# A change to a kernel

A Trainium2 kernel in Tile. Each change is traced through the code before it is run; then its result is given, and at the end why.

## The inputs

From the reference program:

~~~python
D_MODEL = 1024
BATCH = 1
SEQ = 256
DEPTH = 2
RWKV_HEADS = 8
RWKV_HEAD_DIM = 64
RWKV_WIDTH = RWKV_HEADS * RWKV_HEAD_DIM
DECAY_LORA = 64
ICLR_LORA = 64
GATE_LORA = 128
RWKV_GN_EPS = 64e-5
RWKV_COLS = 3 * RWKV_WIDTH + DECAY_LORA + ICLR_LORA + GATE_LORA
RWKV_SPLITS = (RWKV_WIDTH, 2 * RWKV_WIDTH, 3 * RWKV_WIDTH, 3 * RWKV_WIDTH + DECAY_LORA, 3 * RWKV_WIDTH + DECAY_LORA + ICLR_LORA)
NSA_Q_HEADS = 8
NSA_KV_HEADS = 2
NSA_GROUP = NSA_Q_HEADS // NSA_KV_HEADS
NSA_HEAD_DIM = 64
NSA_WIDTH = NSA_Q_HEADS * NSA_HEAD_DIM
CMP_STRIDE = 16
CMP_BLOCK = 2 * CMP_STRIDE
CMP_HIDDEN = 256
SEL_BLOCK = 64
SEL_TOPK = 16
WINDOW = 512
Q_BLOCK = 128
FORCE_SCORE = 1e4
NEG_INF = -1e30
ROPE_THETA = 500000.0
ROPE_DIM = NSA_HEAD_DIM // 4
KV_COLS = 6 * NSA_KV_HEADS * NSA_HEAD_DIM
NSA_GATE_COLS = 3 * NSA_Q_HEADS
MERGE_COLS = 2 * D_MODEL
IN_COLS = RWKV_COLS + NSA_WIDTH + KV_COLS + NSA_GATE_COLS + MERGE_COLS
N_EXPERTS = 16
N_GROUPS = 4
TOP_K = 2
D_EXPERT = 512
~~~

The reference program's inputs, by name, type and shape:

~~~text
x: float32 [1, 256, 1024]
c: float32 [1, 1024]
w_ada: float32 [2, 1024, 6144]
b_ada: float32 [2, 6144]
norm_g: float32 [2, 2, 1024]
w_in: float32 [2, 1024, 5144]
b_in: float32 [2, 5144]
rwkv_mu: float32 [2, 1792]
rwkv_w0: float32 [2, 512]
rwkv_w2: float32 [2, 64, 512]
rwkv_a0: float32 [2, 512]
rwkv_a2: float32 [2, 64, 512]
rwkv_g2: float32 [2, 128, 512]
rwkv_k_k: float32 [2, 512]
rwkv_k_a: float32 [2, 512]
rwkv_r_k: float32 [2, 8, 64]
rwkv_gn_g: float32 [2, 512]
rwkv_gn_b: float32 [2, 512]
qk_norm_g: float32 [2, 4, 64]
cmp_pos: float32 [2, 2, 32, 64]
cmp_w1: float32 [2, 2, 2048, 256]
cmp_w2: float32 [2, 2, 256, 64]
w_up_rwkv: float32 [2, 512, 1024]
w_up_nsa: float32 [2, 512, 1024]
w_out: float32 [2, 1024, 1024]
router_w: float32 [1024, 16]
router_b: float32 [16]
exp_w_gate: float32 [2, 16, 1024, 512]
exp_w_up: float32 [2, 16, 1024, 512]
exp_w_down: float32 [2, 16, 512, 1024]
~~~

## The kernel

This version passes the check below. Parts that the changes do not touch are left out, as marked.

~~~python
import itertools
import math
from contextlib import ExitStack, contextmanager
import numpy as np
import concourse.bass as bass
import concourse.tile as tile
from concourse import mybir
from concourse._compat import with_exitstack
F32 = mybir.dt.float32
F32R = mybir.dt.float32r
I32 = mybir.dt.int32
AF = mybir.ActivationFunctionType
ALU = mybir.AluOpType
AX = mybir.AxisListType
T = 256
D = 1024
# ... lines 17 to 25 stand in the diff
K = dict(mlo=0, olo=0, at='a', pt='a', ss='v', ch=0, kp='v', bon='p', al='v', ysq='p', ya='p', yc='v', tha='p', ar='p', m='v', rsq='a', rope='p', ps=(2, 2, 2, 1, 1), mab=(0, 0, 0))
MS, MP, MQ = K["mab"]
XB = 4
SQV = 0
DUM = 0
RA_N, RB_N, RC_N, RE_N = 3, 5, 7, 2
NEG = -1e30
TINY = float(np.finfo(np.float32).tiny)
DEC = 0.5 * math.exp(-0.5)
GELU_C = math.sqrt(2.0 / math.pi)
MAGIC = float(0x5F3759DF)
# ... lines 37 to 44 stand in the diff
R_B, R_G = 0, 1304
NR = 1304 + 256
M_WA, M_G2, M_C2, M_CP, M_WG = 0, 512, 1024, 1280, 1312
NM = 1312 + 192
def _rope(pos):
    inv = np.power(np.float32(500000.0), -np.arange(8, dtype=np.float32) * np.float32(2.0) / np.float32(16))
    ang = pos.astype(np.float32)[:, None] * inv[None, :].astype(np.float32)
    return np.cos(ang).astype(np.float32), np.sin(ang).astype(np.float32)
def _constants():
    m_, c = np.zeros((128, NC), np.float32), np.zeros((128, NR_), np.float32)
    p = np.arange(128)
    m_[:, C_ID:C_ID + 128] = np.eye(128)
    c[:, C_B64:C_B64 + 128] = p[:, None] // 64 == p[None, :] // 64
    m_[:, C_TRI:C_TRI + 128] = p[:, None] < p[None, :]
    s, t = (p % 64)[:, None], np.arange(64)[None, :]
# ... lines 60 to 62 left out
    c[:, C_AM + 128:C_AM + 256] = np.where(p[None, :] <= p[:, None], 0.0, NEG)
    n = np.arange(16)
    for qt in range(2):
        for g in range(2):
            m = np.full((128, 2, 16), NEG, np.float32)
            ok = (n[None, :] * 16 + 31 <= (qt * 128 + p)[:, None]) & (n[None, :] < 15)
            m[:, g, :] = np.where(ok, 0.0, NEG)
# ... lines 70 to 72 left out
    for i, l in enumerate((8, 16, 32)):
        m = (s // (2 * l) == t // (2 * l)) & ((s // l) % 2 == 0) & ((t // l) % 2 == 1)
        c[:, C_LM + 64 * i:C_LM + 64 * i + 64] = m
    c[:, C_BM:C_BM + 8] = s // 8 == np.arange(8)[None, :]
    c[:, C_DJ:C_DJ + 8] = (p % 8)[:, None] == np.arange(8)[None, :]
# ... lines 78 to 83 stand in the diff
    co, si = _rope(np.arange(16) * 16 + 31)
    c[:32, C_CC:C_CC + 8] = np.tile(co, (2, 1))
    c[:32, C_CS:C_CS + 8] = np.tile(si, (2, 1))
    c[:, C_ST:C_ST + 32] = (p % 32)[:, None] == np.arange(32)[None, :]
    c[:, C_RI] = p >= 31
    c[:, C_RI + 1] = 1.0
    return np.concatenate([m_, c], axis=1)
@with_exitstack
def tile_trunk(ctx: ExitStack, tc: tile.TileContext, a: dict, layers=L, dump=None):
    nc = tc.nc
    ve, ac, po, pe, sp = nc.vector, nc.scalar, nc.gpsimd, nc.tensor, nc.sync
    dump = dump or (lambda *x: None)
    cst = ctx.enter_context(tc.tile_pool(name="cst", bufs=1))
    ringa = ctx.enter_context(tc.tile_pool(name="ringa", bufs=RA_N, reuse_waits="tile"))
    ringd = ctx.enter_context(tc.tile_pool(name="ringd", bufs=1, reuse_waits="tile"))
    lay = ctx.enter_context(tc.tile_pool(name="lay", bufs=1))
    tn = ctx.enter_context(tc.tile_pool(name="tn", bufs=2))
    phase = {}
    def psum_phase(name, **bufs):
# ... lines 103 to 105 left out
        phase["pool"] = phase["stack"].enter_context(
            tc.tile_pool(name="ps" + name, bufs=2, space=bass.MemoryType.PSUM, reuse_waits="tile"))
        phase["bufs"] = bufs
    def ps(tag):
        return phase["pool"].tile([128, 512], F32, name="ps_" + tag, tag=tag, bufs=phase["bufs"][tag])
    C = cst.tile([128, NC], F32, name="C")
    ac.dma_start(C[:, 0:128], a["cst"][:, 0:128])
    ident = C[:, C_ID:C_ID + 128]
    ones = cst.tile([128, 128], F32, name="ones")
    ve.memset(ones, 1.0)
# ... lines 116 to 118 left out
    rw = cst.tile([128, NK * NE + NE], F32, name="rw")
    @contextmanager
    def later(n):
        tc.cur_priority += n
        yield
        tc.cur_priority -= n
    def load(name, *idx, pool=None):
        w = (pool or ringa).tile([128, 2048], F32, name="w", tag="w")
        src = a[name]
        for i in idx:
            src = src[i]
        sp.dma_start(w, src)
        return w
    def rsqrt_n(x, n, pool, parts=128):
        it = pool.tile([128, n], I32, name="rs_i", tag=f"rs_i{n}", bufs=2)[:parts]
        h = pool.tile([128, n], F32, name="rs_h", tag=f"rs_h{n}", bufs=2)[:parts]
        t = pool.tile([128, n], F32, name="rs_t", tag=f"rs_t{n}", bufs=2)[:parts]
        ve.tensor_scalar(it, x.bitcast(I32), 1, None, op0=ALU.logical_shift_right)
# ... lines 137 to 172 left out
        ve.tensor_scalar(cs, cs, 0.5, 0.5, op0=ALU.mult, op1=ALU.add)
# ... lines 174 to 185 left out
        for tt in range(2):
# ... lines 187 to 201 left out
        for tt in range(2):
# ... lines 203 to 211 left out
    def split(hi, lo, x, e=ve):
        ac.activation(hi, x, AF.Copy)
        e.tensor_sub(lo, x, hi.bitcast(F32))
    def split_w(pool, w, e=ve):
        wh, wl = [pool.tile([128, NK, 128], F32R, name=f"w2{i}", tag=f"w2{i}") for i in range(2)]
# ... lines 217 to 223 left out
    persist = {}
# ... lines 225 to 234 left out
    with tc.tile_pool(name="start", bufs=8, reuse_waits="tile") as start:
        csx = start.tile([128, NK, 32], F32, name="csx", tag="csx", bufs=1)
        ve.tensor_copy(csx, bc(cs.unsqueeze(2), [128, NK, 32]))
        part = start.tile([128, 1], F32, name="part", tag="part", bufs=1)
        ve.memset(part, 1.0 / 32)
        for ci in range(4):
            p = ps("mm")
# ... lines 242 to 254 left out
    for l in range(layers):
# ... lines 256 to 261 left out
        hT = lay.tile([128, NK, T + 1], F32, name="hT", tag="hT")
# ... lines 263 to 266 left out
        R = lay.tile([128, NR_], F32, name="R", tag="R")
# ... lines 268 to 288 left out
        win = persist.pop("win", {})
        def wcol(ci, l=l, win=win):
# ... lines 291 to 295 left out
        RP = ExitStack()
        rk3 = RP.enter_context(tc.tile_pool(name=f"ri{l}", bufs=1, reuse_waits="tile", side="right"))
        rk2 = RP.enter_context(tc.tile_pool(name=f"rk{l}", bufs=1, reuse_waits="tile", side="right"))
        RQ = ExitStack()
        rk1 = RQ.enter_context(tc.tile_pool(name=f"rp{l}", bufs=1, reuse_waits="tile"))
        def rt(shape, name, bufs=1, dt=F32):
            return (rk3 if name in ("Xs", "TT", "Tm", "Al") else rk2).tile([128] + shape, dt, name=name, tag=name, bufs=bufs)
        def rp(shape, name, bufs=1, dt=F32):
            return rk1.tile([128] + shape, dt, name=name, tag=name, bufs=bufs)
        def proj(col, j, out):
            ci, o = col
            w = wcol(ci)
            p = ps("mm")
# ... lines 309 to 321 left out
        crow = lay.tile([128, D], F32, name="crow", tag="crow")
        sp.dma_start(crow, a["c"].to_broadcast([128, D]))
        for i in range(4):
            t = rt([4, 64], "Xs", 2).rearrange("p c n -> p (c n)")
            part = crow[:, 256 * i:256 * i + 256]
# ... lines 327 to 335 left out
        ac.activation(sgl, x13, AF.Tanh, scale=0.5)
        ve.tensor_scalar(sgl, sgl, 0.5, 0.5, op0=ALU.mult, op1=ALU.add)
# ... lines 338 to 348 left out
        def channels(p):
            cols = [((2 + 3 * p + i) // 2, 128 * ((2 + 3 * p + i) % 2)) for i in range(3)]
# ... lines 351 to 355 left out
        def prep(p):
# ... lines 357 to 412 left out
            rkp = rp([T], "iG")
# ... lines 414 to 446 left out
        def inverse(p, AR, AT, RB, SC, UV, bkt, GP, gT, bon):
            heads = [slice(64 * h, 64 * h + 64) for h in range(2)]
            def products(p, x, y):
                for c in range(4):
                    for s in heads:
                        pe.matmul(p[s, c * 64:c * 64 + 64], lhsT=x[s, c, :], rhs=y(s, c), start=True, stop=True,
                                  skip_group_check=True)
                return p[:, 0:256].rearrange("p (c n) -> p c n", c=4)
            def turned(x):
                p = products(ps("rw"), x, lambda s, c: ident[s, s])
# ... lines 457 to 467 left out
            pab = ps("rw")
# ... lines 469 to 471 left out
            X = rt([4, 8], "X", 2)
# ... lines 473 to 477 left out
            TT = rt([4, 64], "TT", 2)
# ... lines 479 to 481 left out
            for li in range(3):
                Al = rt([4, 64], "Al", 2)
                ENG[K["al"]].tensor_mul(Al, AT, R[:, C_LM + 64 * li:C_LM + 64 * li + 64].unsqueeze(1).to_broadcast([128, 4, 64]))
                px = products(ps("rw"), Al, lambda s, c: Tm[s, c, :])
                Xs = rt([4, 64], "Xs", 2)
                ac.activation(Xs, px, AF.Copy)
                p2 = products(ps("rw"), Xs, lambda s, c: TT[s, c, :])
                TTn = rt([4, 64], "TT", 2) if li < 2 else TTd
                ve.tensor_sub(TTn, TT, p2)
                TT = TTn
# ... lines 492 to 494 left out
        def chain(p, TTd, AR, AT, RB, SC, UV, bkt, GP, gT, bon):
# ... lines 496 to 498 left out
            for c in range(4):
                for h in range(2):
                    s = slice(64 * h, 64 * h + 64)
                    pe.matmul(pR[s, c * 64:c * 64 + 64], lhsT=SC[:, c, s], rhs=UV[:, c, s], start=(c == 0), stop=(c == 0),
                              skip_group_check=True)
                if c:
                    pe.matmul(pR[:, c * 64:c * 64 + 64], lhsT=AR[:, c, 0:128], rhs=S, start=False, stop=True,
                              skip_group_check=True)
# ... lines 507 to 523 left out
                if c < 3:
                    for h in range(2):
                        s = slice(64 * h, 64 * h + 64)
                        pe.matmul(pS[s, 0:64], lhsT=bkt[:, c, s], rhs=UV[:, c, s], start=True, stop=True,
                                  skip_group_check=True)
# ... lines 529 to 538 left out
                if c:
                    pe.matmul(pY[:, c * 64:c * 64 + 64], lhsT=AR[:, c, 128:256], rhs=S, start=False, stop=True,
                              skip_group_check=True)
# ... lines 542 to 582 left out
        def nt(shape, name, bufs=1, dt=F32, pool=None):
# ... lines 584 to 620 left out
            p = ps("mm")
# ... lines 622 to 624 left out
            p = ps("mm")
# ... lines 626 to 650 left out
            p = ps("mm")
# ... lines 652 to 664 left out
            ph = ps("mm")
# ... lines 666 to 762 left out
        def nt(shape, name, bufs=1, dt=F32):
# ... lines 764 to 802 left out
        for g in range(2):
            E = []
            for qt in range(2):
# ... lines 806 to 811 left out
                    p = ps("rw" if r % 2 else "tr")
# ... lines 813 to 828 left out
                for r in range(4):
                    for b in range(2):
                        if K["ss"] == "a" or (K["ss"] == "x" and b):
                            ac.activation(S_[:, r, b, 0:n], S_[:, r, b, 0:n], AF.Copy, scale=sm_[:, r, b:b + 1])
# ... lines 833 to 836 left out
            for hp in range(2):
# ... lines 838 to 840 left out
                for i in range(2):
                    r = 2 * hp + i
                    PT = PTs[:, 768 * i:768 * i + 768].rearrange("p (b n) -> p b n", b=2)
                    for b in range(2):
                        p = ps("rw" if b else "tr")
                        pe.transpose(p[:, 0:128], E[0][:, r, b, 0:128], ident)
                        pe.transpose(p[:, 128:256], E[1][:, r, b, 0:128], ident)
                        pe.transpose(p[:, 256:384], E[1][:, r, b, 128:256], ident)
# ... lines 849 to 851 left out
                for b in range(2):
                    for i in range(2):
                        pe.matmul(po_[64 * i:64 * i + 64, 0:256], lhsT=VS[:, 0, b, 64 * g:64 * g + 64],
                                  rhs=pts[i][:, b, 0:256], start=(b == 0), stop=False, skip_group_check=True)
                    for i in range(2):
                        pe.matmul(po_[64 * i:64 * i + 64, 128:256], lhsT=VS[:, 1, b, 64 * g:64 * g + 64],
                                  rhs=pts[i][:, b, 256:384], start=False, stop=False, skip_group_check=True)
                for i in range(2):
                    pe.matmul(po_[64 * i:64 * i + 64, 0:256], lhsT=VC[:, 2 * hp + i, :], rhs=PcT[:, g, :],
                              start=False, stop=True, skip_group_check=True)
                ac.activation(ybT[:, 2 * g + hp, :], po_[:, 0:256], AF.Copy)
        dump(f"yb{l}", ybT)
        merges(16, h2)
        while todo:
# ... lines 866 to 869 left out
        E_ = ExitStack()
        ringb = E_.enter_context(tc.tile_pool(name=f"ringb{l}", bufs=RB_N, reuse_waits="tile", side="right"))
        bg = E_.enter_context(tc.tile_pool(name=f"bg{l}", bufs=1, reuse_waits="tile", side="right"))
        U = ExitStack()
        wsp = U.enter_context(tc.tile_pool(name=f"wsu{l}", bufs=2, reuse_waits="tile", side="right"))
        mm_ = U.enter_context(tc.tile_pool(name=f"mm{l}", bufs=1, reuse_waits="tile", side="right"))
        mx_ = P.enter_context(tc.tile_pool(name=f"mx{l}", bufs=1, reuse_waits="tile"))
        y2, m2 = [[p_.tile([128, NK, T], F32R, name=f"{n}2{i}") for i in range(2)] for n, p_ in (("y", mx_), ("m", mm_))]
        ms_ = lay.tile([128, 1024], F32, name="ms_", tag="hT")
        gmh = tn.tile([128, NK], F32, name="gmh", tag="gmh")
# ... lines 880 to 893 stand in the diff
        for j in range(NK):
            p = ps("mm")
            w2 = [wsp.tile([128, NK, 128], F32R, name=f"w2{i}", tag=f"w2{i}") for i in range(2)]
            for i in range(2):
                ks = slice(4 * i, 4 * i + 4)
# ... lines 899 to 901 left out
            ve.scalar_tensor_tensor(m1, mth[:, 2 * j, :], 1.0, p[:, 0:256], op0=ALU.add, op1=ALU.mult)
            ve.scalar_tensor_tensor(m, mth[:, 2 * j + 1, :], 1.0, p[:, 256:512], op0=ALU.add, op1=ALU.mult)
            ENG[K["m"]].tensor_add(m, m, m1)
            split(m2[0][:, j, :], m2[1][:, j, :], m)
# ... lines 906 to 912 stand in the diff
        hs = hb[:, 0:512]
        rwg = hs[:, 0:128].rearrange("p (k e) -> p k e", e=NE)
        ve.tensor_mul(rwg, rw[:, 0:NK * NE].rearrange("p (k e) -> p k e", e=NE), bc(G2.unsqueeze(2), [128, NK, NE]))
        ht = bg.tile([128, 2, D], F32, name="ht", tag="ht")
        pL = ps("rc")
        for d in range(NK):
            pe.matmul(pL[0:16, 64:65], lhsT=rw[:, 16 * d:16 * d + 16], rhs=mod[:, 24 + d:25 + d], start=(d == 0),
                      stop=(d == NK - 1), skip_group_check=True)
        lg = tn.tile([128, 128], F32, name="lg", tag="nt1")
        ve.tensor_copy(lg[0:16], pL[0:16, 64:65].to_broadcast([16, 128]))
        pl = ps("tr")
        pe.transpose(pl[:, 0:16], lg[0:16], ident[0:16, 0:16])
        lb = lay.tile([128, 16], F32, name="lb", tag="lb")
        ac.activation(lb, pl[:, 0:16], AF.Copy)
        ss = tn.tile([128, 2, 4], F32, name="ss", tag="ss")
        for d in range(NK):
            w = wo[d // 2]
            p = ps("mm")
            mm3(p[:, 0:T], split_w(wsp, w[:, :, (d % 2) * 128:(d % 2) * 128 + 128], po if K["olo"] and d % K["olo"] == 2 else ve), m2)
            ve.scalar_tensor_tensor(xT[:, d, :], p[:, 0:T], gmh[:, d:d + 1], xT[:, d, :], op0=ALU.mult, op1=ALU.add)
            if d % 2:
                p = ps("tr")
                for i in range(2):
                    for tt in range(2):
                        pe.transpose(p[:, tt * 256 + i * 128:tt * 256 + i * 128 + 128],
                                     xT[:, d - 1 + i, tt * 128:tt * 128 + 128], ident)
                junk = [tn.tile([128, T], F32, name="nt1", tag="nt1") for _ in range(2)]
# ... lines 940 to 946 left out
                ac.activation(ht[:, :, d * 128 - 128:d * 128 + 128], p.rearrange("p (a n) -> p a n", a=2), AF.Copy)
            for tt in range(2):
                pe.matmul(pL[:, 16 * tt:16 * tt + 16], lhsT=xT[:, d, tt * 128:tt * 128 + 128], rhs=rwg[:, d, :],
                          start=(d == 0 and tt == 0), stop=(d == NK - 1), skip_group_check=True)
# ... lines 951 to 953 left out
        def mt(shape, name, bufs=1, dt=F32):
            return mo.tile([128] + shape, dt, name=name, tag=name, bufs=bufs)
        gfh = mt([NK], "gfh")
        ve.tensor_scalar(gfh, mod[:, 40:48], 0.5, None, op0=ALU.mult)
        ms = tn.tile([128, 2], F32, name="ms", tag="ms")
        ve.tensor_reduce(ms, ss, axis=AX.X, op=ALU.add)
        ve.tensor_scalar(ms, ms, 1.0 / D, 1e-6, op0=ALU.mult, op1=ALU.add)
        rs = rsqrt(ms, 2, tn)
        rs2 = rsqrt(ms, 2, tn)
        sco = mt([2, 16], "sco")
# ... lines 964 to 969 stand in the diff
        g8 = ssc.rearrange("p a (g i) -> p (a g) i", i=4)
        pr6 = hs[:, 160:208].rearrange("p (a b) -> p a b", b=6)
        ve.tensor_add(pr6[:, :, 0:3], g8[:, :, 0:3], g8[:, :, 1:4])
        ve.tensor_add(pr6[:, :, 3:5], g8[:, :, 0:2], g8[:, :, 2:4])
        ve.tensor_add(pr6[:, :, 5:6], g8[:, :, 0:1], g8[:, :, 3:4])
        gs = hs[:, 208:216].rearrange("p (a b) -> p a b", b=4)
        ve.tensor_reduce(gs.rearrange("p a g -> p (a g)"), pr6, axis=AX.X, op=ALU.max)
        hsTs = [hb[:, o:o + 4 * n].rearrange("p (f s) -> p f s", f=4) for o, n in ((512, 128), (1024, 64))]
        scr = hb[:, 512:1024]
        def ranks(x, m, name):
            xi, xj = x.unsqueeze(3).to_broadcast([128, m, 4, 4]), x.unsqueeze(2).to_broadcast([128, m, 4, 4])
            o = 32 * (m - 2)
            gt, eq = [scr[:, o + i * 16 * m:o + (i + 1) * 16 * m].rearrange("p (m i j) -> p m i j", m=m, i=4) for i in range(2)]
            ve.tensor_tensor(gt, xj, xi, op=ALU.is_gt)
            ve.tensor_tensor(eq, xj, xi, op=ALU.is_equal)
            low = C[:, C_LOW:C_LOW + 16].rearrange("p (i j) -> p i j", i=4).unsqueeze(1).to_broadcast([128, m, 4, 4])
            ve.tensor_mul(eq, eq, low)
            ve.tensor_add(gt, gt, eq)
            r = hs[:, 384 + 8 * (m - 2):384 + 8 * (m - 2) + 4 * m].rearrange("p (m i) -> p m i", i=4)
            ve.tensor_reduce(r, gt, axis=AX.X, op=ALU.add)
            return r
        gr = ranks(gs, 2, "g")
        ve.tensor_scalar(gr, gr, 0.0, None, op0=ALU.is_equal)
        er = ranks(g8, 8, "e")
        sel = mt([2, 16], "sel")
        s8 = sel.rearrange("p a (g i) -> p (a g) i", i=4)
        ve.tensor_scalar(s8, er, 1.5, None, op0=ALU.is_lt)
        ve.tensor_mul(s8, s8, gr.rearrange("p a g -> p (a g)").unsqueeze(2).to_broadcast([128, 8, 4]))
        wt = mt([2, 16], "wt")
        ve.tensor_mul(wt, sco, sel)
        wsum = mt([2], "wsum")
# ... lines 1001 to 1078 stand in the diff
                ac.activation(h[:, o], p_g[:, o], AF.Tanh, scale=0.5)
                ve.scalar_tensor_tensor(h[:, o], h[:, o], 1.0, p_g[:, o], op0=ALU.add, op1=ALU.mult)
                ve.scalar_tensor_tensor(h[:, o], p_u[:, o], sw, h[:, o], op0=ALU.mult, op1=ALU.mult)
        def turn(h, parts, hsT):
            for i in range(2):
                p = ps("tr")
                for f in range(2):
                    pe.transpose(p[:, f * parts:f * parts + parts], h[:, 256 * i + f * 128:256 * i + f * 128 + 128],
                                 ident[0:parts, 0:parts])
                ac.activation(hsT[:, 2 * i:2 * i + 2].rearrange("p f s -> p (f s)"), p[:, 0:2 * parts], AF.Copy)
        def scatter(p, cols, pss=None, store=False):
            split(ys[:, 0], ys[:, 1], p)
            for j in range(0, len(cols), 2):
                p = ps("rw")
                for i, (d, o, ohT) in enumerate(cols[j:j + 2]):
                    for n in range(2):
                        pe.matmul(p[:, i * 256:i * 256 + 256], lhsT=ys[:, n, o:o + 128], rhs=ohT, start=(n == 0), stop=(n == 1),
                                  skip_group_check=True)
                for i, (d, o, ohT) in enumerate(cols[j:j + 2]):
                    ve.scalar_tensor_tensor(xT[:, d, :], p[:, i * 256:i * 256 + 256], gfh[:, d:d + 1], xT[:, d, :],
                                            op0=ALU.mult, op1=ALU.add)
                    if store:
# ... lines 1101 to 1192 stand in the diff
                scatter(p2[n], [(d, 128 * (d % 4), ohTs[i % 2]) for d in range(4 * n, 4 * n + 4)], pss,
                        last and l + 1 == layers)
            if pss is not None:
                persist["pr"] = rs_rows(norm_rs(pss))
        E_.close()
        if l + 1 < layers:
            psum_phase(f"A{l + 1}", **dict(zip(("mm", "tr", "rw", "sq", "rc"), K["ps"])))
        dump(f"xo{l}", xT)
    phase["stack"].close()
def _layout(inp):
    f = {k: np.asarray(v) for k, v in inp.items()}
# ... lines 1204 to 1207 left out
    vec, rows, mis, win, cmpw, up, out = [], [], [], [], [], [], []
    for l in range(L):
        b = f["b_in"][l]
        bm = b[3096:].reshape(2, 8, 128).transpose(1, 0, 2).reshape(16, 128)
        vec.append(np.concatenate([
# ... lines 1213 to 1215 left out
            col(f["c"][0], 8)], axis=1))
        rows.append(np.concatenate([b[2304:3072], b[1792:2304], b[3072:3096], f["qk_norm_g"][l].reshape(-1)]))
        w = f["w_in"][l]
        r_, k_, v_ = w[:, 0:512], w[:, 512:1024], w[:, 1024:1536]
        cols = [w[:, 1536:1792]]
        for p in range(4):
            cols += [z[:, p * 128:p * 128 + 128] for z in (r_, k_, v_)]
        cols += [w[:, 2304:3072], w[:, 1792:2304], w[:, 3096:].reshape(D, 2, 8, 128).transpose(0, 2, 1, 3).reshape(D, 2048)]
        win.append(np.concatenate(cols, axis=1).reshape(NK, 128, 20, 256).transpose(2, 1, 0, 3).reshape(20, 128, 2048))
        mis.append(np.concatenate([
            np.concatenate([f["rwkv_w2"][l], f["rwkv_a2"][l]], axis=0), f["rwkv_g2"][l],
            f["cmp_w2"][l].reshape(2, 2, 128, 64).transpose(2, 0, 1, 3).reshape(128, 256),
            f["cmp_pos"][l].reshape(2, 16, 128).transpose(2, 0, 1).reshape(128, 32),
            w[:, 3072:3096].reshape(NK, 128, 24).transpose(1, 0, 2).reshape(128, 192)], axis=1))
        cmpw.append(f["cmp_w1"][l].reshape(2, 2, 8, 128, 256).transpose(0, 1, 3, 2, 4).reshape(2, 2, 128, 2048))
        up.append(np.stack([f[n][l].reshape(4, 128, 2, 512)[:, :, h].transpose(1, 0, 2).reshape(128, 2048)
                            for h in range(2) for n in ("w_up_rwkv", "w_up_nsa")]))
        out.append(f["w_out"][l].reshape(NK, 128, 4, 256).transpose(2, 1, 0, 3).reshape(4, 128, 2048))
    r["vec"], r["row"], r["mis"], r["win"] = (np.stack(z) for z in (vec, rows, mis, win))
    r["cmp"], r["up"], r["out"] = (np.stack(z) for z in (cmpw, up, out))
    r["ada0"] = f["w_ada"][0, :, 0:2048].reshape(2, 4, 128, 4, 512).transpose(3, 0, 2, 1, 4).reshape(4, 2, 128, 2048)
    r["ada"] = f["w_ada"].reshape(L, D, 12, 2, 2, 128).transpose(0, 2, 3, 5, 4, 1).reshape(L, 12, 2, 128, 2048)
    r["c"] = f["c"]
    r["router"] = np.concatenate([f["router_w"].reshape(NK, 128, NE).transpose(1, 0, 2).reshape(128, NK * NE),
                                  np.broadcast_to(f["router_b"], (128, NE))], axis=1)
    r["exp"] = np.stack([f["exp_w_gate"].reshape(L, NE, 2, 4, 128, 512).transpose(0, 1, 2, 4, 3, 5).reshape(L, NE, 2, 128, 2048),
                         f["exp_w_up"].reshape(L, NE, 2, 4, 128, 512).transpose(0, 1, 2, 4, 3, 5).reshape(L, NE, 2, 128, 2048),
                         f["exp_w_down"].reshape(L, NE, 2, 2, 128, D).transpose(0, 1, 2, 4, 3, 5).reshape(L, NE, 2, 128, 2048)],
                        axis=2)
# ... lines 1245 to 1260 left out
~~~

## The check

Each version is built for the chip and then run in the instruction-level simulator with its race detector on. The run must end, and the outputs must be finite and agree with the reference within bounds. A version can fail by a data race, a semaphore race, a deadlock, NaN or inf, wrong values, a read of memory that it has not written, or a refusal by the build. The simulator fills memory that was never written with NaN and refuses most reads of bytes that still belong to an earlier tile. Tile gives a tile its slot at its first write; tiles of one tag take their slots in the order in which the code first writes them, while other ready work may be reordered; a deadlock over slots is found when the kernel is built.

## Change 1, to the kernel above

~~~diff
--- before.py
+++ after.py
@@ -17,9 +17,9 @@
 L = 2
 NK = D // 128
 NE = 16
-NPAIR = NE // 2
-ORDER = (0, 1, 6, 7, 2, 3, 4, 5)
-CAP = 64
+FIRST = (4, 5, 12, 13)
+CAPS = (32,) * 5 + (64,) * 6 + (96,)
+UNITS = (((0, 32), (1, 32), (2, 32), (3, 32)), ((11, 96), (4, 32)), ((5, 64), (6, 64)), ((7, 64), (8, 64)), ((9, 64), (10, 64)))
 LATER = 0
 PW = (2,)
 STEPS = "x0 p0 x1 p1 a i0 a i1 a k c0 a b x2 p2 h0 a i2 a c1 a x3 h1 p3 i3 a a q0 z c2 c3 q1 q2 q3 m6 r"
@@ -37,8 +37,8 @@
 V_ADA, V_NG, V_BIN, V_MU, V_W0, V_A0, V_KK, V_KA, V_RK, V_GNG, V_GNB, V_BM, V_C = (
     0, 48, 64, 78, 92, 96, 100, 104, 108, 112, 116, 120, 136)
 NV = 144
-C_ID, C_TRI, C_IO, C_LOW = 0, 128, 256, 512
-NC = 528
+C_ID, C_TRI, C_IO, C_LOW, C_KEY = 0, 128, 256, 512, 528
+NC = 544
 C_B64, C_SM, C_AM, C_CM, C_B8, C_LM, C_BM, C_DJ, C_RM, C_COS, C_SIN, C_CC, C_CS, C_RI, C_ST = (
     0, 128, 384, 640, 768, 896, 1088, 1096, 1104, 1360, 1376, 1392, 1400, 1408, 1410)
 NR_ = 1442
@@ -78,6 +78,7 @@
     m_[:, C_IO:C_IO + 256] = np.arange(256)[None, :]
     c[:, C_RM:C_RM + 256] = (np.arange(256) % 64 > 0)[None, :]
     m_[:, C_LOW:C_LOW + 16] = (np.arange(4)[None, :] < np.arange(4)[:, None]).reshape(1, 16)
+    m_[:, C_KEY:C_KEY + 16] = np.arange(16) + 16384.0 * np.isin(np.arange(16), FIRST)
     co, si = _rope(np.arange(T))
     c[:, C_COS:C_COS + 16] = co.reshape(2, 128, 8).transpose(1, 0, 2).reshape(128, 16)
     c[:, C_SIN:C_SIN + 16] = si.reshape(2, 128, 8).transpose(1, 0, 2).reshape(128, 16)
@@ -880,14 +881,26 @@
         ve.tensor_scalar(gmh, mod[:, 16:24], 0.5, None, op0=ALU.mult)
         wu = [load("up", l, i, pool=ringb).rearrange("p (k n) -> p k n", k=4) for i in range(4)]
         wo = [load("wout", l, q, pool=ringb).rearrange("p (k n) -> p k n", k=NK) for q in range(4)]
-        chunks = [(2 * q + e, m, r) for q in ORDER for m in range(3) for r in range(2) for e in range(2)]
-        loaded = {}
+        units = [[(FIRST[0], 64), (FIRST[1], 64)], [(FIRST[2], 64), (FIRST[3], 64)]]
+        units += [[(("s", q), n) for q, n in u] for u in UNITS]
+        chunks = [(e, m, r) for u in units for m in range(3) for r in range(2) for e, n in u]
+        loaded, places_, done = {}, {}, [0]
         slots = []
-        def fetch(upto):
-            while len(loaded) < min(upto, len(chunks)):
+        def expert(e):
+            if isinstance(e, int):
+                return e
+            if e not in places_:
+                q = e[1]
+                places_[e] = nc.values_load(order[0:1, q:q + 1], engines=(mybir.EngineType.SP,), min_val=0, max_val=NE - 1)
+            return places_[e]
+        def fetch(n=0):
+            done[0] += n
+            while len(loaded) < min(done[0] + len(slots), len(chunks)):
                 i = len(loaded)
-                c = chunks[i]
-                loaded[c] = load("exp", l, *c, pool=slots[i % len(slots)])
+                e, m, r = chunks[i]
+                w = slots[i % len(slots)].tile([128, 2048], F32, name="w", tag="w")
+                sp.dma_start(w, a["exp"][l, expert(e), m, r])
+                loaded[chunks[i]] = w
         for k in range(4):
             split(y2[0][:, k, :], y2[1][:, k, :], yaT[:, k, :])
             split(y2[0][:, 4 + k, :], y2[1][:, 4 + k, :], ybT[:, k, :])
@@ -906,7 +919,7 @@
         P.close()
         ringc = E_.enter_context(tc.tile_pool(name=f"ringc{l}", bufs=RC_N, reuse_waits="tile"))
         slots += [ringa] * RA_N + [ringd] + [ringc] * RC_N + [ringb] * RB_N
-        fetch(len(slots))
+        fetch()
         G2 = lay.tile([128, NK], F32, name="G2", tag="G2")
         ve.scalar_tensor_tensor(G2, mod[:, 32:40], 1.0, v[:, V_NG + 8:V_NG + 16], op0=ALU.add, op1=ALU.mult)
         hb = lay.tile([128, 1280], F32, name="hb", tag="R")
@@ -964,6 +977,11 @@
         for tt in range(2):
             ve.scalar_tensor_tensor(sco[:, tt], pL[:, 16 * tt:16 * tt + 16], rs[:, tt:tt + 1], lb, op0=ALU.mult, op1=ALU.add)
         ac.activation(sco, sco, AF.Tanh, scale=0.5)
+        hth = mt([2, D], "hth", dt=F32R)
+        htl = lay.tile([128, NK, T + 1], F32R, name="htl", tag="hT").rearrange("p k t -> p (k t)")[:, 0:2 * D].rearrange(
+            "p (a n) -> p a n", a=2)
+        for tt in range(2):
+            ac.activation(hth[:, tt], ht[:, tt], AF.Copy, scale=rs2[:, tt:tt + 1])
         ve.tensor_scalar(sco, sco, 0.5, 0.5, op0=ALU.mult, op1=ALU.add)
         ssc = hs[:, 128:160].rearrange("p (a b) -> p a b", b=16)
         ve.tensor_add(ssc, sco, rw[:, 128:144].unsqueeze(1).to_broadcast([128, 2, 16]))
@@ -1001,78 +1019,81 @@
         ve.tensor_reduce(wsum, wt, axis=AX.X, op=ALU.add)
         ve.reciprocal(wsum, wsum)
         ve.tensor_mul(wt, wt, wsum.unsqueeze(2).to_broadcast([128, 2, 16]))
-        hth = mt([2, D], "hth", dt=F32R)
-        htl = lay.tile([128, NK, T + 1], F32R, name="htl", tag="hT").rearrange("p k t -> p (k t)")[:, 0:2 * D].rearrange(
-            "p (a n) -> p a n", a=2)
-        for tt in range(2):
-            ac.activation(hth[:, tt], ht[:, tt], AF.Copy, scale=rs2[:, tt:tt + 1])
-        ac.activation(ht[:, 0], ht[:, 0], AF.Copy, scale=rs2[:, 0:1])
-        po.tensor_sub(htl[:, 0], ht[:, 0], hth[:, 0].bitcast(F32))
-        ve.scalar_tensor_tensor(htl[:, 1, 0:512], ht[:, 1, 0:512], rs2[:, 1:2], hth[:, 1, 0:512].bitcast(F32), op0=ALU.mult,
-                                op1=ALU.subtract)
-        ac.activation(ht[:, 1, 512:], ht[:, 1, 512:], AF.Copy, scale=rs2[:, 1:2])
-        po.tensor_sub(htl[:, 1, 512:], ht[:, 1, 512:], hth[:, 1, 512:].bitcast(F32))
-        if DUM:
-            pd = ps("rw")
-            for _ in range(DUM):
-                pe.matmul(pd[:, 0:128], lhsT=ones, rhs=ones, start=True, stop=True, skip_group_check=True)
         pC = ps("tr")
         tri = C[:, C_TRI:C_TRI + 128]
         pe.matmul(pC[:, 0:32], lhsT=tri, rhs=sel.rearrange("p a e -> p (a e)"), start=True, stop=False, skip_group_check=True)
         pe.matmul(pC[:, 16:32], lhsT=ones, rhs=sel[:, 0, :], start=False, stop=True, skip_group_check=True)
+        for tt in range(2):
+            ve.scalar_tensor_tensor(htl[:, tt], ht[:, tt], rs2[:, tt:tt + 1], hth[:, tt].bitcast(F32), op0=ALU.mult,
+                                    op1=ALU.subtract)
         both = hs[:, 216:232]
         ve.tensor_add(both, sel[:, 0, :], sel[:, 1, :])
         pe.matmul(pC[:, 32:48], lhsT=ones, rhs=both, start=True, stop=True, skip_group_check=True)
         rkp = mt([2, 16], "rkp")
         ve.scalar_tensor_tensor(rkp, pC[:, 0:32].rearrange("p (a e) -> p a e", a=2), 1.0, sel, op0=ALU.add, op1=ALU.mult)
         ve.tensor_scalar(rkp, rkp, -1.0, None, op0=ALU.add)
-        cmx = hs[:, 232:240]
-        ve.tensor_reduce(cmx, pC[:, 32:48].rearrange("p (q e) -> p q e", e=2), axis=AX.X, op=ALU.max)
-        cni = mt([24], "cni", dt=I32)
-        ve.tensor_copy(cni[:, 0:16], pC[:, 32:48])
-        ve.tensor_copy(cni[:, 16:24], cmx)
-        cnt = [nc.values_load(cni[0:1, 16 + q:17 + q], min_val=0, max_val=T) for q in range(NPAIR)]
+        num = mt([16], "num")
+        ve.tensor_copy(num, pC[:, 32:48])
         psum_phase(f"M{l}", mm=4, tr=2, rw=2)
-        OH = mt([2, 256], "OH", dt=F32R)
-        OWs = [x[:, 0:256].rearrange("p (a e s) -> p a e s", a=2, e=2) for x in (hs, scr)]
-        ohTs, ohTx = [mt([T], f"ohT{i}", dt=F32R) for i in range(2)], OH
+        ohTs = [mt([T], f"ohT{i}", dt=F32R) for i in range(2)]
         sws = [mt([1], f"sw{i}") for i in range(3)]
         ys = lay.tile([128, 2, 512], F32R, name="ys", tag="crow")
         xeA = mt([NK, T], "xeA")
         xeB = bg.tile([128, 2, D], F32, name="xeB", tag="ht").rearrange("p a n -> p (a n)").rearrange("p (k t) -> p k t", k=NK)
         xes = [xeA, xeB]
         iota = C[:, C_IO:C_IO + 256]
-        def gather(xe):
+        def gather(OH, xe, n=T):
             for kq in range(4):
                 p = ps("rw")
                 for k in range(2):
                     kk_ = 2 * kq + k
                     for i, h in enumerate((hth, htl)):
                         for tt in range(2):
-                            pe.matmul(p[:, k * 256:k * 256 + 256], lhsT=h[:, tt, kk_ * 128:kk_ * 128 + 128], rhs=OH[:, tt],
+                            pe.matmul(p[:, k * 256:k * 256 + n], lhsT=h[:, tt, kk_ * 128:kk_ * 128 + 128], rhs=OH[:, tt, 0:n],
                                       start=(i == 0 and tt == 0), stop=(i == 1 and tt == 1), skip_group_check=True)
                 for k in range(2):
                     kk_ = 2 * kq + k
-                    ac.activation(xe[:, kk_, 0:T], p[:, k * 256:k * 256 + 256], AF.Identity, scale=G2[:, kk_:kk_ + 1],
+                    ac.activation(xe[:, kk_, 0:n], p[:, k * 256:k * 256 + n], AF.Identity, scale=G2[:, kk_:kk_ + 1],
                                   bias=mod[:, 24 + kk_:25 + kk_])
-        def gather4(e0, xe):
-            for tt in range(2):
-                ve.tensor_tensor(OH[:, tt].rearrange("p (e s) -> p e s", e=4),
-                                 iota[:, 0:64].unsqueeze(1).to_broadcast([128, 4, 64]),
-                                 rkp[:, tt, e0:e0 + 4].unsqueeze(2).to_broadcast([128, 4, 64]), op=ALU.is_equal)
-            gather(xe)
-        def places(cols, sw, put, OW):
-            for tt in range(2):
-                for i, (e, s0) in enumerate(cols):
-                    ve.tensor_scalar(OW[:, tt, i], iota[:, s0:s0 + 64], rkp[:, tt, e:e + 1], wt[:, tt, e:e + 1],
-                                     op0=ALU.is_equal, op1=ALU.mult)
+        def first(x, i):
+            return x.rearrange("p t (a e) -> p t a e", a=2)[:, :, i, 4:6]
+        def blocks_of(i):
+            if i < 2:
+                return [(first(rkp, i), first(wt, i), 2, 64)]
+            u = UNITS[i - 2]
+            if len({n for _, n in u}) == 1:
+                q, n = u[0]
+                return [(srt[:, 0:2, q:q + len(u)], srt[:, 2:4, q:q + len(u)], len(u), n)]
+            return [(srt[:, 0:2, q:q + 1], srt[:, 2:4, q:q + 1], 1, n) for q, n in u]
+        OHs = {}
+        def pick(us, xe):
+            OH = mt([2, 256], "OH", 1, F32R)
+            o = 0
+            for i in us:
+                OHs[i] = OH[:, :, o:o + 128]
+                for rk, _, m, n in blocks_of(i):
+                    out = OH[:, :, o:o + m * n].rearrange("p t (e s) -> p t e s", e=m)
+                    ve.tensor_tensor(out, iota[:, 0:n].unsqueeze(1).unsqueeze(1).to_broadcast([128, 2, m, n]),
+                                     rk.unsqueeze(3).to_broadcast([128, 2, m, n]), op=ALU.is_equal)
+                    o += m * n
+            gather(OH, xe, o)
+        def spread(OW, sw, put):
             pw = ps("tr")
             for tt in range(2):
-                pe.transpose(pw[:, tt * 128:tt * 128 + 128], OW[:, tt].rearrange("p e s -> p (e s)"), ident)
+                pe.transpose(pw[:, tt * 128:tt * 128 + 128], OW[:, tt], ident)
             if sw is not None:
                 ve.tensor_reduce(sw, pw[:, 0:T], axis=AX.X, op=ALU.add)
             for out, sl in put:
                 ve.tensor_scalar(out, pw[sl, 0:T], 0.0, None, op0=ALU.is_gt)
+        def prepare(i):
+            OW = mt([2, 128], "OW")
+            o = 0
+            for _, w, m, n in blocks_of(i):
+                ve.tensor_mul(OW[:, :, o:o + m * n].rearrange("p t (e s) -> p t e s", e=m),
+                              OHs[i][:, :, o:o + m * n].bitcast(F32).rearrange("p t (e s) -> p t e s", e=m),
+                              w.unsqueeze(3).to_broadcast([128, 2, m, n]))
+                o += m * n
+            spread(OW, sws[i % 2], ((ohTs[i % 2], slice(0, 128)),))
         def gated(p_g, p_u, sw, h):
             for i in range(2):
                 o = slice(256 * i, 256 * i + 256)
@@ -1101,92 +1122,125 @@
                         sp.dma_start(a["out"][:, d, :], xT[:, d, :])
                     if pss is not None:
                         sumsq(pss, d, xes[0][:, d, :])
+        def lanes(i):
+            o = 0
+            for e, n in units[i]:
+                for w in (64,) if n == 64 else (32,) * (n // 32):
+                    yield e, o, w
+                    o += w
         def hidden(i):
-            e0, xe = 2 * ORDER[i], xes[(i // 2) % 2]
+            xe = xes[(i // 2) % 2]
             pg, pu = ps("mm"), ps("mm")
             for m, p in ((0, pg), (1, pu)):
-                for k in range(NK):
-                    for e in range(2):
-                        w = loaded[e0 + e, m, k // 4].rearrange("p (k n) -> p k n", k=4)
-                        o = 128 * (i % 2) + 64 * e
-                        pe.matmul(p[64 * e:64 * e + 64, :], lhsT=xe[:, k, o:o + 64], rhs=w[:, k % 4, :],
-                                  start=(k == 0), stop=(k == NK - 1), skip_group_check=True)
+                for r in range(2):
+                    for k in range(4 * r, 4 * r + 4):
+                        for e, o, n in lanes(i):
+                            w = loaded[e, m, r].rearrange("p (k n) -> p k n", k=4)
+                            x = 128 * (i % 2) + o
+                            pe.matmul(p[o:o + n, :], lhsT=xe[:, k, x:x + n], rhs=w[:, k % 4, :],
+                                      start=(k == 0), stop=(k == NK - 1), skip_group_check=True)
+                    fetch(len(units[i]))
             gated(pg, pu, sws[i % 2], hs)
         def down(i, hsT):
-            e0 = 2 * ORDER[i]
             p2 = [ps("mm"), ps("mm")]
-            for r, n, g, e in itertools.product(range(2), repeat=4):
-                w = loaded[e0 + e, 2, r].rearrange("p (k n) -> p k n", k=2)
-                pe.matmul(p2[n][64 * e:64 * e + 64, :], lhsT=hsT[:, 2 * r + g, 64 * e:64 * e + 64],
-                          rhs=w[:, g, n * 512:n * 512 + 512], start=(r + g == 0), stop=(r + g == 2), skip_group_check=True)
+            for r in range(2):
+                for g, n in itertools.product(range(2), repeat=2):
+                    for e, o, m in lanes(i):
+                        w = loaded[e, 2, r].rearrange("p (k n) -> p k n", k=2)
+                        pe.matmul(p2[n][o:o + m, :], lhsT=hsT[:, 2 * r + g, o:o + m],
+                                  rhs=w[:, g, n * 512:n * 512 + 512], start=(r + g == 0), stop=(r + g == 2), skip_group_check=True)
+                fetch(len(units[i]))
             return p2
         lo, hi = slice(0, 64), slice(64, 128)
-        def block_hidden(e, b, wl, xe, hsT):
-            places(((e, 64 * b), (e, 64 * b)), sws[2], (), OWs[1])
-            p = ps("mm")
-            for k in range(NK):
-                for m in range(2):
-                    w = wl[m, k // 4].rearrange("p (k n) -> p k n", k=4)
-                    pe.matmul(p[64 * m:64 * m + 64, :], lhsT=xe[:, k, 64 * b:64 * b + 64], rhs=w[:, k % 4, :],
-                              start=(k == 0), stop=(k == NK - 1), skip_group_check=True)
-            gated(p[0:64], p[64:128], sws[2][0:64], scr[0:64])
-            turn(scr[0:64], 64, hsT)
-        def block_down(e, b, wl, hsT):
-            po.memset(ohTx.bitcast(F32), 0.0)
-            places(((e, 64 * b), (e, 64 * b)), None, ((ohTx[lo, 0], lo), (ohTx[hi, 1], hi)), OWs[1])
-            p = ps("mm")
-            for f in range(4):
-                w = wl[2, f // 2].rearrange("p (k n) -> p k n", k=2)
-                for m in range(2):
-                    pe.matmul(p[64 * m:64 * m + 64, :], lhsT=hsT[:, f, :], rhs=w[:, f % 2, 512 * m:512 * m + 512],
-                              start=(f == 0), stop=(f == 3), skip_group_check=True)
-            scatter(p, [(d, 128 * (d % 4), ohTx[:, d // 4]) for d in range(NK)])
-        def extra(i, xe, part, again=False):
-            with tc.If(cnt[ORDER[i]] > CAP):
-                for j in range(2):
-                    e = 2 * ORDER[i] + j
-                    n = nc.values_load(cni[0:1, e:e + 1], min_val=0, max_val=T)
-                    with tc.If(n > CAP):
-                        wl = {(m, r): load("exp", l, e, m, r, pool=ringb if m or r else ringc) if again else loaded[e, m, r]
-                              for m in range(3) for r in range(2)}
-                        if part != 1 or again:
+        def rest(xe):
+            with tc.If(nc.values_load(over[0:1, 16:17], min_val=0, max_val=T) > 0):
+                rk2 = mt([2, 16], "rk2")
+                ve.tensor_sub(rk2, rkp, cap.unsqueeze(1).to_broadcast([128, 2, 16]))
+                OW = scr[:, 0:256].rearrange("p (a s) -> p a s", a=2)
+                for e in range(NE):
+                    n = nc.values_load(over[0:1, e:e + 1], min_val=0, max_val=T)
+                    with tc.If(n > 0):
+                        wl = {(m, r): load("exp", l, e, m, r, pool=ringb if m or r else ringe) for m in range(3) for r in range(2)}
+                        OH = mt([2, 256], "OH", 1, F32R)
+                        for tt in range(2):
+                            ve.tensor_scalar(OH[:, tt], iota, rk2[:, tt, e:e + 1], None, op0=ALU.is_equal)
+                        gather(OH, xe)
+                        def block(b):
                             for tt in range(2):
-                                ve.tensor_scalar(OH[:, tt], iota, rkp[:, tt, e:e + 1], None, op0=ALU.is_equal)
-                            gather(xe)
-                            with tc.If(n > 2 * CAP):
-                                for b in (2, 3):
-                                    block_hidden(e, b, wl, xe, hsTs[1])
-                                    block_down(e, b, wl, hsTs[1])
-                            block_hidden(e, 1, wl, xe, hsTs[1])
-                        if part or again:
-                            block_down(e, 1, wl, hsTs[1])
-        def prepare(i):
-            q = ORDER[i]
-            places(((2 * q, 0), (2 * q + 1, 0)), sws[i % 2], ((ohTs[i % 2], slice(0, 128)),), OWs[0])
+                                for i in range(2):
+                                    ve.tensor_scalar(OW[:, tt, 64 * i:64 * i + 64], iota[:, 64 * b:64 * b + 64], rk2[:, tt, e:e + 1],
+                                                     wt[:, tt, e:e + 1], op0=ALU.is_equal, op1=ALU.mult)
+                            ohTx = mt([2, T], "OH", 1, F32R)
+                            po.memset(ohTx.bitcast(F32), 0.0)
+                            spread(OW, sws[2], ((ohTx[lo, 0], lo), (ohTx[hi, 1], hi)))
+                            p = ps("mm")
+                            for k in range(NK):
+                                for m in range(2):
+                                    w = wl[m, k // 4].rearrange("p (k n) -> p k n", k=4)
+                                    pe.matmul(p[64 * m:64 * m + 64, :], lhsT=xe[:, k, 64 * b:64 * b + 64], rhs=w[:, k % 4, :],
+                                              start=(k == 0), stop=(k == NK - 1), skip_group_check=True)
+                            gated(p[0:64], p[64:128], sws[2][0:64], scr[0:64])
+                            turn(scr[0:64], 64, hsTs[1])
+                            p = ps("mm")
+                            for f in range(4):
+                                w = wl[2, f // 2].rearrange("p (k n) -> p k n", k=2)
+                                for m in range(2):
+                                    pe.matmul(p[64 * m:64 * m + 64, :], lhsT=hsTs[1][:, f, :], rhs=w[:, f % 2, 512 * m:512 * m + 512],
+                                              start=(f == 0), stop=(f == 3), skip_group_check=True)
+                            scatter(p, [(d, 128 * (d % 4), ohTx[:, d // 4]) for d in range(NK)])
+                        block(0)
+                        for b in range(1, 4):
+                            with tc.If(n > 64 * b):
+                                block(b)
+        def sort():
+            key = mt([16], "key")
+            ve.scalar_tensor_tensor(key, num, 16.0, C[:, C_KEY:C_KEY + 16], op0=ALU.mult, op1=ALU.add)
+            t = hb[:, 512:1280].rearrange("p (a b c) -> p a b c", a=4, b=12)
+            t2 = t.rearrange("p a b c -> p (a b c)")[:, 0:256].rearrange("p (a b) -> p a b", a=16)
+            ve.tensor_tensor(t2, key.unsqueeze(1).to_broadcast([128, 16, 16]), key.unsqueeze(2).to_broadcast([128, 16, 16]),
+                             op=ALU.is_lt)
+            rank = mt([16], "rank")
+            ve.tensor_reduce(rank, t2, axis=AX.X, op=ALU.add)
+            perm = hs[:, 128:320].rearrange("p (a b) -> p a b", a=12)
+            ve.tensor_tensor(perm, rank.unsqueeze(1).to_broadcast([128, 12, 16]),
+                             iota[:, 0:12].unsqueeze(2).to_broadcast([128, 12, 16]), op=ALU.is_equal)
+            ve.tensor_mul(t[:, 0], perm, iota[:, 0:16].unsqueeze(1).to_broadcast([128, 12, 16]))
+            ve.tensor_reduce(order_, t[:, 0], axis=AX.X, op=ALU.add)
+            ve.tensor_copy(order, order_)
+            for x, o in ((rkp, 0), (wt, 2)):
+                ve.tensor_mul(t[:, o:o + 2], x.unsqueeze(2).to_broadcast([128, 2, 12, 16]),
+                              perm.unsqueeze(1).to_broadcast([128, 2, 12, 16]))
+            ve.tensor_reduce(srt, t, axis=AX.X, op=ALU.add)
+            ve.tensor_scalar(cap, rank, 4.5, -32.0, op0=ALU.is_lt, op1=ALU.mult)
+            ve.tensor_scalar(key, rank, 11.0, 32.0, op0=ALU.is_equal, op1=ALU.mult)
+            ve.scalar_tensor_tensor(cap, cap, 64.0, key, op0=ALU.add, op1=ALU.add)
+            ve.tensor_sub(key, num, cap)
+            ve.tensor_scalar(key, key, 0.0, None, op0=ALU.max)
+            ve.tensor_copy(over[:, 0:16], key)
+            ve.tensor_reduce(rank[:, 0:1], key, axis=AX.X, op=ALU.max)
+            ve.tensor_copy(over[:, 16:17], rank[:, 0:1])
+        order_, srt, cap = mt([12], "order_"), mt([4, 12], "srt"), mt([16], "cap")
+        order, over = mt([12], "order", dt=I32), mt([17], "over", dt=I32)
         ringe = E_.enter_context(tc.tile_pool(name=f"ringe{l}", bufs=RE_N, reuse_waits="tile"))
         slots += [ringe] * RE_N
-        nring = len(slots)
-        fetch(nring)
-        gather4(2 * ORDER[0], xes[0])
+        fetch()
+        pick((0, 1), xes[0])
         prepare(0)
-        for i in range(NPAIR):
-            last = i == NPAIR - 1
-            other = xes[1 - (i // 2) % 2]
+        sort()
+        for i in range(len(units)):
+            last = i == len(units) - 1
             hidden(i)
-            fetch(12 * i + nring + 8 * (i == 0))
-            if i:
-                extra(i, other, 2)
-                fetch(12 * i + 8 + nring)
             if last:
-                extra(0, other, 0, again=True)
                 if l + 1 < layers:
-                    persist["win"] = {ci: load("win", l + 1, ci).rearrange("p (k n) -> p k n", k=NK) for ci in range(RA_N)}
+                    persist["win"] = {ci: load("win", l + 1, ci).rearrange("p (k n) -> p k n", k=NK) for ci in range(RA_N - 1)}
+                rest(xes[1 - (i // 2) % 2])
             turn(hs, 128, hsTs[0])
             p2 = down(i, hsTs[0])
-            fetch(12 * i + 12 + nring)
+            if last and l + 1 < layers:
+                persist["win"][RA_N - 1] = load("win", l + 1, RA_N - 1).rearrange("p (k n) -> p k n", k=NK)
             if not last:
                 if i % 2:
-                    gather4(2 * ORDER[i + 1], other)
+                    pick([j for j in (i + 1, i + 2) if j < len(units)], xes[((i + 1) // 2) % 2])
                 prepare(i + 1)
             pss = ps("mm") if last and l + 1 < layers else None
             for n in range(2):
~~~

### Trace

1. The diff, in order.
 - Constants: `NPAIR`, `ORDER`, `CAP` go; `FIRST`, `CAPS`, `UNITS` come. `NC` 528 to 544, with new key columns at 528.
 - `fetch`: counts finished chunks in `done` and loads at a runtime expert index, read by SP from `order`.
 - `hth` and `htl` move; `cni` and the `if DUM:` block go; `num` comes.
 - `pick`, `spread`, `prepare` replace `gather4` and `places`. `OH`, one tile before, becomes several tiles of its one-buffer tag; `OW` is new.
 - `lanes`, `hidden`, `down`: PSUM outputs 32 or 64 partitions wide.
 - `rest` handles overflow once, at the end; `sort` writes `order`, `srt`, `cap`, `over` using `hb`.
 - Main loop over 7 units; the next layer's `win` loads split 2 + 1.

2. Chunk counts. Units 0 and 1 have two experts, unit 2 has four, units 3 to 6 have two. Six (m, r) pairs each give 12+12+24+12·4 = 96 chunks. The q values are 0,1,2,3,11,4,5 to 10: all twelve, once each, so the keys of `loaded` are unique. Expert indices 0 to 15 fit the stacked `exp` array [L, 16, 3, 2, 128, 2048].

3. Slots. `slots` is 3 ringa, 1 ringd, 7 ringc, 5 ringb = 16, so the first `fetch()` loads chunks 0..15. After ringe there are 18, and chunks 16 and 17 take indices 16 and 17. Chunk 18 takes index 0. Does a load ever want a slot whose reader comes later in the code? `hidden(0)` after m=0, r=0 sets `done` to 2 and loads 18 and 19, over chunks 0 and 1, just read. Unit 2 starts at `done` = 24; its first pair is four chunks, then `fetch(4)` loads 42..45 over 24..27. Chunk order (m, r, e) equals the reading order in `hidden` and `down`. No wait cycle arises.

4. When is `order` first needed? Chunk 24 is reached when `done` is 6 or more, inside `hidden(0)`. `sort()` stands before `hidden(0)`, and `ve.tensor_copy(order, order_)` is in it. SP waits for the Vector write; the earlier loads that `sort` depends on are already issued. Closed.

5. End of ring. Last unit: chunks 84..95. Chunks 90, 91, 92 sit at indices 0, 1, 2 (ringa). Two `win` loads before `down` replace 90 and 91 (m=1, r=1, read by `hidden`). The third comes after `down`, which reads 92. `rest` uses ringb and ringe: ringb's latest are 83..87, ringe's 88 and 89, all read already. Chunks 93, 94, 95 are in ringd and ringc, untouched. Within `rest`, five ringb loads and one ringe load fit the 5 and 2 buffers. Closed.

6. `sort` by hand. `key` = 16·count + e, plus 16384 for experts 4, 5, 12, 13; the largest ordinary key is 4096+15, so those four get ranks 12..15 and no ties exist. `t2[i, j]` is `key_j < key_i`, so its row sum is the rank of i. `perm[q, e]` is `rank_e == q` for q 0..11, in `hs` 128..319. `t` takes 4·12·16 = 768 floats, exactly `hb` 512..1279. `srt` rows 0,1 are rkp and 2,3 are wt. All operands have at most three free dims, as `ranks` has. Every read column is written first: `t[:, 0]`, then `t[:, 0:2]` and `t[:, 2:4]` before the full reduce.

7. Capacities. `cap` = -32·(rank<4.5) + 64 + 32·(rank==11): 32 for ranks 0..4, 96 for 11, 64 otherwise, including the FIRST experts. This matches `UNITS` (q 0..4 with 32, 5..10 with 64, 11 with 96). `over` = max(count−cap, 0), between 0 and 256. `rk2` = rkp − cap is negative for unselected or handled tokens, so `rest` picks only the remainder. No token is doubled or lost.

8. `pick` and `prepare`. `first(rkp, 0)` views (a=2, e=8) and takes 4:6, experts 4 and 5; i=1 gives 12 and 13. Unit 3 fills 96+32 = 128 columns; unit 2 fills 4·32. Thus `OW` is fully written before its transposes. Is `OH` overwritten while still wanted? `pick(2,3)` stands at the end of i=1; `prepare(1)` read `OHs[1]` at the end of i=0. `pick(4,5)` stands at i=3 after `prepare(3)` at i=2; `pick(6)` at i=5 after `prepare(5)` at i=4. In `rest`, the new `OH` is consumed by `gather` before `ohTx` takes that slot; later blocks need only `xe`. Closed.

9. Gather buffers. Units 0,1 use `xes[0]`, 2,3 `xes[1]`, 4,5 `xes[0]`, 6 `xes[1]`. `pick(6)` writes 128 columns and unit 6 reads 0..127. `rest` at i=6 takes `xes[0]`, whose last readers are units 4 and 5. `xeB` takes tag `ht` after both `htl` instructions read `ht`. `htl` is written in full for tt 0 and 1 before `gather`.

10. PSUM. Unit 3 lanes: 0, 32, 64 of expert 11 and 96 of expert 4, each 32 wide. The Trainium skill's PSUM page states that `first_mm` clears its bank only over the quadrants written; each lane has its own quadrant, and 64-wide lanes have two. So `start=(k == 0)` per lane damages no neighbour. Start partition 96 is among the positions the TensorE page allows. In `gather`, the k=1 start clears bits of the finished k=0 group, not data. Banks mm=4, tr=2, rw=2 make 8.

11. `rest` and `hb`. It stands between `hidden(6)`, which leaves its result in `hs` (0..511), and `turn(hs, ...)`. It writes `scr` (512..1023) and `hsTs[1]` (1024..1279) only. `hsTs[0]`, which shares `scr`, is written afterwards. `ohTx` is fully zeroed before the two halves are written. The GpSimd memset is in SBUF. Blocks b=1..3 run under `n > 64*b`, and block 0 under `n > 0`: up to 256 are covered.

12. Space. New in `mo`: OW 1024 B, srt 192, rk2 128, over 68, num, key, rank, cap 64 each, order and order_ 48 each; `cni` (96 B) goes. With 64 B in `C`, growth is about 1.8 KiB. The rings hold 144 KiB before the other tiles, so the margin may be small, but left-out tiles prevent a total. This stays open.

13. Weighing. Slot reuse, ranking, capacities, scratch overlap and PSUM flags all close. The riskiest new access is the third `win` load against chunk 92 in ringa, closed by its place after `down(i, hsTs[0])`. What remains is the unsummed space and the runtime-indexed DMA at build. The forecast is that the version passes.

Verdict before the run: it passes the check (chance of passing: 73 in 100).

### Result

The version passed the check. It also gave the right result on a Trainium2 chip.

## Why change 1 passed

A near version deadlocked:

~~~text
DeadlockException: Deadlock detected!
Tile R_11723 (needed by I-11766, InstDMACopy from kernel.py::321) is waiting for a slot of tag 'R' (without tag= or offset=, a tile's tag is its name) of pool 'lay' (bufs=1); all of that tag's slots are held by hb_3438.
Tile w_5099 (needed by I-5100, InstDMACopy from kernel.py::131) is waiting for a slot of tag 'w' (without tag= or offset=, a tile's tag is its name) of pool 'ringa' (bufs=3); all of that tag's slots are held by w_4914, w_5095, w_5097.
[cut]
~~~

From that version to this one:

~~~diff
--- before.py
+++ after.py
@@ -1161,5 +1161,5 @@
                     n = nc.values_load(over[0:1, e:e + 1], min_val=0, max_val=T)
                     with tc.If(n > 0):
-                        wl = {(m, r): load("exp", l, e, m, r, pool=ringc) for m in range(3) for r in range(2)}
+                        wl = {(m, r): load("exp", l, e, m, r, pool=ringb if m or r else ringe) for m in range(3) for r in range(2)}
                         OH = mt([2, 256], "OH", 1, F32R)
                         for tt in range(2):
@@ -1233,8 +1233,10 @@
             if last:
                 if l + 1 < layers:
-                    persist["win"] = {ci: load("win", l + 1, ci).rearrange("p (k n) -> p k n", k=NK) for ci in range(RA_N)}
+                    persist["win"] = {ci: load("win", l + 1, ci).rearrange("p (k n) -> p k n", k=NK) for ci in range(RA_N - 1)}
                 rest(xes[1 - (i // 2) % 2])
             turn(hs, 128, hsTs[0])
             p2 = down(i, hsTs[0])
+            if last and l + 1 < layers:
+                persist["win"][RA_N - 1] = load("win", l + 1, RA_N - 1).rearrange("p (k n) -> p k n", k=NK)
             if not last:
                 if i % 2:
~~~

The narrowest place is the end of the ring. With 18 slots, unit 6's chunks are 84 to 95. Chunks 90, 91 and 92 lie in `ringa`, 93 in `ringd`, and 94 and 95 in `ringc`. `hidden(6)` reads up to 91, while 92 to 95 wait for `down`.

The passing code loads `range(RA_N - 1)`, two `win` tiles, before `rest` and `down`, over 90 and 91. The third load stands after `p2 = down(i, hsTs[0])`, which reads 92.

The near version loaded all `RA_N` before `down`. Its message says `w_5099` waits in `ringa`, whose slots are held by `w_4914`, `w_5095` and `w_5097`. By the order of first writes in `ringa` these are chunk 92 and the first two `win` tiles. The reader of 92 comes later in the code, behind `rest`, but neither `rest` nor that reader depends on this `win` load, so the load alone closes no cycle. The `R` wait on `hb_3438` is likely a consequence, since `turn` and `down` never proceed.

The other altered line closes the cycle, by count: `down`, which reads 94 and 95, waits for `turn`, whose `hsTs[0]` shares `scr` with `rest`. Six loads from `ringc` find only five slots free of 94 and 95. `ringb` and `ringe` hold 83 to 89, all already read. The printed message does not name `ringc`, so that part has no run of its own. The rule by which the tiles are named, slots granted in code order of first writes, comes from the check's text.

The trace in hindsight. Step 5 decided it: it places 92 in `ringa`, 93 to 95 in `ringd` and `ringc`, and sees that `ringb` and `ringe` are already read.

Step 4 is false in "Chunk 24 is reached when `done` is 6 or more". At 6 the bound is 6 + 18 = 24, so only chunks 0 to 23 are loaded; 24 comes at `done` = 8, the fourth `fetch` in `hidden(0)`.

Step 12's "growth is about 1.8 KiB" is a little above the sum of its own figures, which leave out the padding of each tile. Its own figures give 1764 − 96 + 64 = 1732 bytes, about 1.7 KiB.

Step 10 is loose in "expert 11" and "expert 4". Unit 3 takes places 11 and 4 of the sorted order, and expert 4 itself belongs to `FIRST` and runs in unit 0; the lanes and their PSUM quadrants are as the step says.

The result settles step 12's open space total and the doubt in step 13 about the runtime-indexed DMA at build.

To carry over. When loads that bypass a shared weight ring's own counter are added at its end, list which chunk each slot holds there. Check that the chunk each new load displaces has its last reader earlier in the code, or one that does not wait for the new load or for the `If` block it stands in.
